# A change to a kernel

A Trainium2 kernel in raw Bass. Each change is traced through the code before it is run; then its result is given, and at the end why.

## The inputs

From the reference program:

~~~python
D_MODEL = 1024
BATCH = 1
SEQ = 512
DEPTH = 1
CTX_LEN = 256
GRID_W = 64
EPS = 1e-6
NEG_INF = -1e30
GDN_HEADS = 4
GDN_DK = 128
GDN_DV = 128
GDN_QKV = GDN_HEADS * (2 * GDN_DK + GDN_DV)
GDN_WIDTH = GDN_HEADS * GDN_DV
SHORT_CONV = 5
CHUNK = 64
ATT_HEADS = 8
ATT_KV_HEADS = 2
ATT_GROUP = ATT_HEADS // ATT_KV_HEADS
ATT_HD = 64
ATT_WIDTH = ATT_HEADS * ATT_HD
ATT_KV_WIDTH = ATT_KV_HEADS * ATT_HD
WINDOW = 128
ATT_BLOCK = 128
ROPE_BASE = 10000.0
AXIS_DIM = ATT_HD // 2
STATE_SIZES = (GDN_QKV, 2 * GDN_HEADS, 2 * GDN_HEADS, ATT_KV_WIDTH, ATT_KV_WIDTH)
REST_SIZES = (GDN_WIDTH, ATT_WIDTH, ATT_WIDTH, D_MODEL, D_MODEL)
N_STATE = GDN_QKV + 4 * GDN_HEADS + 2 * ATT_KV_WIDTH
N_IN = N_STATE + GDN_WIDTH + 2 * ATT_WIDTH + 2 * D_MODEL
DEPTH_2 = 2
PLE_DIM = 256
D_MIX = D_MODEL
MLA_HEADS = 8
MLA_NOPE = 64
MLA_ROPE = 32
MLA_V = 64
Q_LORA = 256
KV_LORA = 128
DIL_HEADS = 8
DIL_HEAD_DIM = 64
DIL_CONFIGS = ((128, 1), (512, 4), (2048, 16))
D_FF = 2816
NEG = -1e30
def setup_inputs(seed=0):
    out = dict(first_inputs(seed))
    for name, value in second_inputs(seed + 1).items():
        if name != "x":
            out[name + "_2"] = value
    return out
def setup_inputs(seed=0):
    import zlib
    import numpy as np
    out = dict(_drawn_inputs(seed))
    spreads = {}
    factors = {'ctx': 2.717,
     'norm_w': 8.0,
     'b_mod': 5.661,
     'a_log': 2.91,
     'gdn_norm_w': 26.702,
     'q_norm_w': 8.0,
     'k_norm_w': 8.0,
     'sink': 8.0,
     'q_norm_2': 58.76,
     'kv_norm_2': 29.912,
     'group_out_norm_2': 26.24,
     'norm_gains_2': 5.724}
    for name, (base, spread) in spreads.items():
        noise = np.random.default_rng([zlib.crc32(name.encode()), seed]).standard_normal(out[name].shape)
        drawn = base * np.exp(spread * noise) if base else spread * noise
        out[name] = jnp.asarray(drawn.astype(out[name].dtype))
    for name, factor in factors.items():
        out[name] = (out[name] * factor).astype(out[name].dtype)
    return out
~~~

## The kernel

This version passes the check below. Parts that the changes do not touch are left out, as marked.

~~~python
import itertools
import math
from contextlib import ExitStack, contextmanager
import concourse.bass as bass
import numpy as np
from concourse import mybir
F32 = mybir.dt.float32
F32R = mybir.dt.float32r
I32 = mybir.dt.int32
ALU = mybir.AluOpType
ACT = mybir.ActivationFunctionType
AX = mybir.AxisListType.X
P = 128
D = 1024
KD = D // P
SEQ = 512
CTX = 256
TOK = SEQ + CTX
EPS = 1e-6
NEG = -1e30
HEADS = 4
QKV_TILES = 12
TAPS = 5
CHUNK = 128
NCH = TOK // CHUNK
XCH = SEQ // CHUNK
LEVELS = 7
# ... lines 28 to 62 left out
        self.kit, self.at = kit, kit.space + unit * self.UNIT
# ... lines 64 to 68 left out
class Kit:
    SEMS = 39
    def __init__(self, nc, ctx, dram):
# ... lines 72 to 76 left out
        self.residual = ctx.enter_context(nc.sbuf_tensor("residual", [P, KD, SEQ], F32))
# ... lines 78 to 80 left out
        self.w_split = ctx.enter_context(nc.semaphore("w_split"))
# ... lines 82 to 117 left out
    def w_make_hi(self, eng, g):
        if g >= N_GRANULES:
            return
        slot = g % RAW
        eng.wait_ge(self.w_landed[slot], (g - slot) * (16 // RAW) + 16)
        if g >= self.split:
            eng.wait_ge(self.w_used, g - self.split + 1)
        eng.activation(self.w_hi[:, g % self.split].rearrange("p k n -> p (k n)"), self.w_raw[:, slot],
                       ACT.Copy).then_inc(self.w_hi_ready, 1)
    def w_make_lo(self, eng, g):
        if g >= N_GRANULES:
            return
        eng.wait_ge(self.w_hi_ready, g + 1)
        eng.tensor_tensor(self.w_lo[:, g % self.split].rearrange("p k n -> p (k n)"), self.w_raw[:, g % RAW],
                          self.w_hi[:, g % self.split].rearrange("p k n -> p (k n)").bitcast(F32),
                          ALU.subtract).then_inc(self.w_split, 1)
# ... lines 134 to 138 left out
        last = eng.activation(self.w_hi[:, g % self.split].rearrange("p k n -> p (k n)")[:, c], self.w_raw[:, slot, c], ACT.Copy)
# ... lines 140 to 145 left out
        last = eng.tensor_tensor(self.w_lo[:, g % self.split].rearrange("p k n -> p (k n)")[:, c], self.w_raw[:, g % RAW, c],
                                 self.w_hi[:, g % self.split].rearrange("p k n -> p (k n)")[:, c].bitcast(F32), ALU.subtract)
# ... lines 148 to 175 left out
def idle_products(kit, pe, bank, count):
    for _ in range(count):
        pe.matmul(kit.banks[bank][:, 0:HALF], kit.square("ones"), kit.squares[:, 0:2, :].rearrange("p a n -> p (a n)"),
                  start=True, stop=True)
class Normed:
    def __init__(self, kit, sem, buf, src, tiles, gain, rstd, hi, lo, shift=None, offset=None):
        self.buf, self.src, self.tiles, self.gain, self.rstd, self.offset = buf, src, tiles, gain, rstd, offset
        self.hi, self.lo, self.shift = hi, lo, shift
        self.scaled, self.rounded, self.rested = sem("scaled"), sem("rounded"), sem("rested")
    def dve_part(self, dve, first=0, last=None, behind=None):
        last = self.tiles if last is None else last
        def rest(t):
            dve.wait_ge(self.rounded, t + 1)
            if self.shift is None:
                dve.tensor_tensor(self.lo(t), self.buf[:, t % 2], self.hi(t).bitcast(F32),
                                  ALU.subtract).then_inc(self.rested, 1)
            else:
                dve.scalar_tensor_tensor(self.lo(t), self.buf[:, t % 2], self.shift(t), self.hi(t).bitcast(F32), ALU.add,
                                         ALU.subtract).then_inc(self.rested, 1)
        for t in range(first, last):
            if t >= 2:
                dve.wait_ge(self.rested, t - 1)
            if self.offset is not None:
                dve.tensor_scalar(self.buf[:, t % 2], self.src(t), self.gain(t), self.offset(t), ALU.mult,
                                  ALU.add).then_inc(self.scaled, 1)
            elif self.gain(t) is None:
                dve.tensor_tensor(self.buf[:, t % 2], self.src(t), self.rstd(t), ALU.mult).then_inc(self.scaled, 1)
            else:
                dve.scalar_tensor_tensor(self.buf[:, t % 2], self.src(t), self.gain(t), self.rstd(t), ALU.mult,
                                         ALU.mult).then_inc(self.scaled, 1)
            if behind and t in behind:
                behind[t]()
            if t > first:
                rest(t - 1)
        rest(last - 1)
    def act_part(self, act, first=0, last=None):
        last = self.tiles if last is None else last
        for t in range(first, last):
            act.wait_ge(self.scaled, t + 1)
            if self.shift is None:
                act.activation(self.hi(t), self.buf[:, t % 2], ACT.Copy).then_inc(self.rounded, 1)
            else:
                act.activation(self.hi(t), self.buf[:, t % 2], ACT.Identity, bias=self.shift(t)).then_inc(self.rounded, 1)
# ... lines 219 to 227 left out
        self.kit, self.g0, self.gain, self.delta_gain, self.leave = kit, g0, gain, delta_gain, leave
# ... lines 229 to 239 left out
        kit, x = self.kit, self.kit.residual
# ... lines 241 to 290 left out
        half, second = divmod(batch, 2)
# ... lines 292 to 301 left out
        kit, (half, t) = self.kit, divmod(n, KD)
# ... lines 303 to 307 left out
        last = matmul3(pe, kit.banks[self.FIRST_BANKS[m]][:, c], kit.w_tile(self.g0 + m, t),
                       (self.hi[:, t, c], self.lo[:, t, c]), t == 0, t == KD - 1)
# ... lines 310 to 329 left out
        kit, leave = self.kit, self.leave
# ... lines 331 to 340 left out
        for half in range(2):
# ... lines 342 to 361 left out
        kit, leave = self.kit, self.leave
# ... lines 363 to 373 left out
class Exit:
# ... lines 375 to 377 left out
        self.kit, self.factor, self.ends, self.full = kit, factor, ends, KD - len(ends)
# ... lines 379 to 388 left out
    def act_squares(self, act, half):
        for t, src, ready in self.ends:
            act.wait_ge(*self.out_added(t - 2))
            act.wait_ge(*ready(half))
            act.activation(self.sq[:, t % 2, cols(half)], src(half), ACT.Square).then_inc(self.out_squared.sem, 1)
# ... lines 394 to 429 left out
class Last:
    def __init__(self, kit, delta_gain, leave):
        self.kit, self.delta_gain, self.leave = kit, delta_gain, leave
# ... lines 433 to 436 left out
        for half in range(2):
# ... lines 438 to 445 left out
    def act(self, act):
        for half in range(2):
# ... lines 448 to 450 left out
            self.leave.act_squares(act, half)
# ... lines 452 to 454 left out
    def dve(self, dve):
        kit, x = self.kit, self.kit.residual
        for half in range(2):
# ... lines 458 to 464 left out
            for t in range(KD):
                if half:
                    dve.wait_ge(*self.added(t + 1))
                dve.scalar_tensor_tensor(self.buf[:, t], self.leave.source(t, half), self.delta_gain(t),
# ... lines 469 to 477 stand in the diff
            add(KD - 1)
def chain(kit, sublayers):
# ... lines 480 to 500 left out
def beside_gemm(eng, make, g0, k_tiles, tiles, body, beside_first=None, beside_second=None):
    granules = tiles * k_tiles // GK
    make(eng, g0)
    t = 0
    for g in range(granules):
# ... lines 506 to 511 left out
        while g > 0 and t < tiles and (t + 1) * k_tiles <= g * GK:
            body(t)
            t += 1
    for t in range(t, tiles):
# ... lines 516 to 522 left out
        self.kit, self.pos_int, self.pos, self.ang, self.turns, self.half = kit, pos_int, pos, ang, turns, half
# ... lines 524 to 536 left out
        kit, step, n = self.kit, self.step, 0
# ... lines 538 to 575 left out
def spread_columns(kit, pe, columns, blocks, bank=1):
    for b in range(blocks):
        last = pe.matmul(kit.banks[bank][:, b * P:(b + 1) * P], columns[:, b:b + 1].to_broadcast([P, P]),
                         kit.square("ident"), start=True, stop=True)
    return last
class Scales:
    def __init__(self, kit, sem, name, src, width, total, sq, root, columns, out, bank):
        self.kit, self.src, self.width, self.blocks, self.bank = kit, src, width, width // P, bank
        self.total, self.sq, self.root, self.columns, self.out = total, sq, root, columns, out
        self.loaded, self.squared, self.added, self.summed, self.rooted, self.inverted, self.spread, self.copied = (
            sem(f"{name}_{n}") for n in ("loaded", "squared", "added", "summed", "rooted", "inverted", "spread", "copied"))
    def act_squares(self, act, first=0, last=KD):
        if first == 0:
            act.wait_ge(self.loaded, 16)
        for t in range(first, last):
            if t >= 3:
                act.wait_ge(self.added, t - 2)
            act.activation(self.total if t == 0 else self.sq[t % 2], self.src[:, t], ACT.Square).then_inc(self.squared, 1)
    def dve_add(self, dve, t):
        dve.wait_ge(self.squared, t + 1)
        if t >= 2:
            dve.wait_ge(self.added, t - 1)
        dve.tensor_tensor(self.total, self.total, self.sq[t % 2], ALU.add).then_inc(self.added, 1)
# ... lines 599 to 608 left out
    def dve_inverse(self, dve):
        dve.wait_ge(self.rooted, 1)
        dve.reciprocal(self.columns[:, 0:self.blocks], self.root[:, 0:self.blocks]).then_inc(self.inverted, 1)
    def pe_spread(self, pe):
        pe.wait_ge(self.inverted, 1)
        spread_columns(self.kit, pe, self.columns, self.blocks, self.bank + 1).then_inc(self.spread, 1)
# ... lines 615 to 621 left out
class Modulation:
    def __init__(self, kit, sem, name, g0, parts, bank, rows, turned_pair):
        self.kit, self.g0, self.parts, self.bank, self.rows, self.pair = kit, g0, parts, bank, rows, turned_pair
# ... lines 625 to 627 left out
        kit, g = self.kit, self.g0 + n
# ... lines 629 to 646 left out
    def dve_biased(self, dve, mod, first):
        dve.wait_ge(self.turned, 1)
        bias = self.kit.par("b_mod").rearrange("p (a k) -> p a k", a=3)
        for j in range(self.parts):
            src = self.pair[:, 2 * j * P:2 * (j + 1) * P].rearrange("p (c q w) -> p q c w", c=2, q=4)[:, :, :, 0:2]
            dve.tensor_tensor(mod[:, j].rearrange("p (q c) w -> p q c w", c=2), src,
                              bias[:, first + j].rearrange("p (q c) -> p q c", c=2)[:, :, :, None].to_broadcast([P, 4, 2, 2]),
                              ALU.add).then_inc(self.biased, 1)
        dve.wait_ge(self.biased, self.parts)
def opening(kit, ctx_in, rstd_x, rstd_ctx, rstd_columns, spare, scaled_x):
    g0 = kit.take(16)
    q, k, v, qb, zb = spare
    with ExitStack() as ctx:
# ... lines 660 to 662 left out
        with stage(kit) as (block, sem):
            small_loaded, squares_loaded, pos_loaded = sem("small_loaded"), sem("squares_loaded"), sem("pos_loaded")
            cleared, c_ready = sem("cleared"), sem("c_ready")
            of_x = Scales(kit, sem, "x", kit.residual, SEQ, k[:, 0, 0:SEQ], (k[:, 1, 0:SEQ], k[:, 2, 0:SEQ]), roots[:, 0],
                          rstd_columns, rstd_x, 4)
            of_ctx = Scales(kit, sem, "ctx", ctx_in, CTX, v[:, 0, 0:CTX], (v[:, 1, 0:CTX], v[:, 2, 0:CTX]), roots[:, 1],
# ... lines 669 to 673 left out
            def _(sp):
# ... lines 675 to 678 left out
                sp.dma_start(kit.residual[:, :, :], kit.dram["x"]).then_inc(of_x.loaded, 16)
# ... lines 680 to 682 left out
                sp.dma_start(ctx_in[:, :, :], kit.dram["ctx"]).then_inc(of_ctx.loaded, 16)
# ... lines 684 to 694 left out
            def _(act):
                act.wait_ge(small_loaded, 16)
                act.wait_ge(cleared, 1)
                act.activation(kit.c_wide[:, :, 0:2], kit.par("c").rearrange("p (k w) -> p k w", w=2),
                               ACT.Silu).then_inc(c_ready, 1)
                for i in range(2):
# ... lines 701 to 713 stand in the diff
                for n in range(16):
                    modulated.pe_granule(pe, n)
                    if n == 7:
                        pe.wait_ge(squares_loaded, 16)
# ... lines 718 to 726 stand in the diff
                idle_products(kit, pe, 4, 4)
            @block.vector
            def _(dve):
# ... lines 730 to 733 left out
                    next(steps)
                for t in range(1, KD):
                    of_x.dve_add(dve, t)
# ... lines 737 to 750 stand in the diff
                dve.scalar_tensor_tensor(kit.gain[:, :, :], mod[:, 1], 1.0, norm_w, ALU.add, ALU.mult)
def project_state(kit, h_x, h_ctx, q, k, v, plain, normed, spare):
    nc, g0 = kit.nc, kit.granule
    tiles = QKV_TILES + 3
    kit.granule += tiles
    padded, conv = spare
    with ExitStack() as ctx:
        with stage(kit) as (block, sem):
            drained, cleared = sem("drained"), sem("cleared")
            of_x, of_ctx = normed(sem)
# ... lines 761 to 764 left out
            def _(sp):
                fetch_ahead(kit, sp, g0, tiles)
# ... lines 767 to 770 left out
            def _(pe):
                def product(t, n, w):
                    x_bank, c_bank = banks(t)
                    if t == 0:
                        pe.wait_ge(of_x.rested, n + 1)
                    if t == HEADS:
                        pe.wait_ge(of_ctx.rested, n + 1)
                    last = matmul3(pe, x_bank[:, :], w, [a[:, n] for a in h_x], n == 0, n == KD - 1)
# ... lines 779 to 789 stand in the diff
                    if t >= 4:
                        pe.wait_ge(drained, t - 3)
                    pe.wait_ge(kit.w_split, g0 + t + 1)
                    for n in range(KD):
                        last = product(t, n, kit.w_tile(g0 + t, n))
                    last.then_inc(kit.w_used, 1)
            @block.scalar
            def _(act):
                def silu(t):
                    act.wait_ge(conv_ready, t + 1)
                    c = conv[:, t % 2]
                    if t < HEADS:
                        act.activation(q[:, t], c[:, 0:SEQ], ACT.Silu).then_inc(silu_done, 1)
                    else:
                        dst = (k if t < 2 * HEADS else v)[:, t % HEADS]
                        act.activation(dst[:, 0:SEQ], c[:, 0:SEQ], ACT.Silu)
                        act.activation(dst[:, SEQ:TOK], c[:, SEQ + 4:SEQ + 4 + CTX], ACT.Silu).then_inc(silu_done, 1)
                def body(t):
                    act.wait_ge(kit.w_used, g0 + t + 1)
                    x_bank, c_bank = banks(t)
                    if t < QKV_TILES:
# ... lines 811 to 815 left out
                        if t >= HEADS:
                            act.activation(padded[:, t % 2, SEQ + 6:SEQ + 6 + CTX], c_bank[:, 0:CTX],
                                           ACT.Copy).then_inc(padded_ready, 1)
                            act.wait_ge(padded_ready, 2 * t + 2 - HEADS)
# ... lines 820 to 822 left out
                    else:
                        dst = plain[t - QKV_TILES]
                        act.activation(dst[:, 0:SEQ], x_bank[:, :], ACT.Copy)
# ... lines 826 to 833 stand in the diff
                    if 3 <= t + 2 < tiles:
                        kit.w_make_hi(act, g0 + t + 2)
                    if t < HEADS - 1:
                        of_ctx.act_part(act, 3 * t, min(3 * t + 3, KD))
                    body(t)
            @block.vector
            def _(dve):
                def body(t):
                    if t >= QKV_TILES:
                        return
                    dve.wait_ge(padded_ready, t + 1 if t < HEADS else 2 * t + 2 - HEADS)
                    if t >= 2:
                        dve.wait_ge(silu_done, t - 1)
                    width = SEQ if t < HEADS else SEQ + 4 + CTX
# ... lines 848 to 850 left out
                    for j in range(1, TAPS):
                        dve.wait_ge(tap_done, t * (TAPS - 1) + j)
# ... lines 853 to 862 stand in the diff
                    body(t)
def heads_and_gates(kit, h, raw, tokens, heads, tables, loads, gate_cols, g):
# ... lines 865 to 870 left out
    g0 = kit.take(TILES + KD)
    gain_q, gain_k = kit.par("q_norm_w"), kit.par("k_norm_w")
    halves = ((0, SEQ), (SEQ, TOK))
    items = ([(ka[:, a:b], 2, gain_k) for a, b in halves] + [(q[:, t], 1, P ** -0.5) for t in range(HEADS)]
             + [(k[:, t, a:b], 1, 1.0) for t in range(HEADS) for a, b in halves] + [(qb[:, t], 2, gain_q) for t in range(4)])
# ... lines 876 to 882 left out
    with ExitStack() as ctx:
# ... lines 884 to 889 left out
        with stage(kit) as (block, sem):
# ... lines 891 to 909 left out
            over_chunks = lambda x: x[:, None, :].to_broadcast([P, NCH, 8])
# ... lines 911 to 929 left out
            def _(pe):
# ... lines 931 to 959 left out
                def sums(i):
                    b, n = batch(i), ROWS[batch(i)]
                    first, last = batches[b]
                    columns = single[:, 11 - first_row(i):23 - first_row(i)] if b == 1 else paired[:, 6 - first_row(i):6 - first_row(i) + n]
# ... lines 964 to 1058 left out
            def _(act):
# ... lines 1060 to 1064 left out
                def roots(b, mean_over):
                    first, last = batches[b]
# ... lines 1067 to 1366 left out
def delta_inverse(kit, q, k, gate_cols, levels, inverse, attend, q_dec):
    beta, big_g = gate_cols[0], gate_cols[1]
    nc = kit.nc
    H, STEPS = 64, LEVELS - 1
    with ExitStack() as ctx:
# ... lines 1372 to 1374 left out
        u_mat, t_mat, beta_far = sb("u", [P, 2, 2, 4 * H]), sb("t", [P, 2, 2, 4 * H]), sb("beta_far", [P, NCH, HEADS])
        heads = lambda x: x.rearrange("p (h n) -> p h n", h=HEADS)
        column = lambda x, width: x[:, :, None].to_broadcast([P, HEADS, width])
        square = lambda x: x[:, None, :].to_broadcast([P, HEADS, x.shape[1]])
        head_slices = [slice(h * P, (h + 1) * P) for h in range(HEADS)]
        small_slices = [slice(h * H, (h + 1) * H) for h in range(HEADS)]
        ident = kit.square("ident")
        small_ident = levels[:, 0, STEPS]
        upper, under = slice(0, H), slice(H, P)
        far_in, far_out = (under, upper), (upper, under)
        DIRECTIONS = range(2)
        with stage(kit) as (block, sem):
            levels_loaded = sem("levels_loaded")
            two = lambda name: [sem(name + "0"), sem(name + "1")]
            g_rows, differed, clipped, exps, q_exps = two("g_rows"), two("differed"), two("clipped"), two("exps"), two("q_exps")
# ... lines 1390 to 1395 left out
            @block.sync
            def _(sp):
# ... lines 1398 to 1440 stand in the diff
                    u, t = u_mat[:, c % 2], t_mat[:, c % 2]
                    for l in range(LEVELS):
                        for d in DIRECTIONS:
                            if l < STEPS:
                                pe.wait_ge(b_ready[d], STEPS * c + l + 1)
                                b = b_mat[:, d, (STEPS * c + l) % 2]
                            if l == 0:
                                if c:
                                    pe.wait_ge(x_ready[d], STEPS * c)
                                last = blocks(bank[4 + d], b, lambda rows, hs: small_ident[rows])
                            elif l < STEPS:
                                pe.wait_ge(u_ready[d], STEPS * c + l)
                                last = blocks(bank[4 + d], b, lambda rows, hs: u[rows, d, hs])
                            else:
                                pe.wait_ge(u_ready[d], STEPS * c + l)
                                pe.wait_ge(far_ready, c + 1)
                                for hs in small_slices:
# ... lines 1458 to 1463 stand in the diff
                            pe.wait_ge(x_ready[d], STEPS * c + l)
                            pe.wait_ge(t_ready[d], STEPS * c + l)
# ... lines 1466 to 1470 left out
                            if l < STEPS:
                                blocks(bank[6 + d], t[:, d], lambda rows, hs: x_mat[rows, d, hs]).then_inc(u_summed[d], 1)
                                blocks(bank[2 + d], x_mat[:, d], lambda rows, hs: t[rows, d, hs]).then_inc(t_summed[d], 1)
                            else:
                                rows = far_out[d]
                                for hs in small_slices:
# ... lines 1477 to 1483 stand in the diff
                    dve.wait_ge(g_rows[d], c + 1)
                    if c:
                        dve.wait_ge(exps[d], 2 * c)
                        dve.wait_ge(attend_ready[d], min(c, XCH))
                    dve.tensor_tensor(heads(low[:, d]), heads(bank[d][:, :]), column(big_g[:, d, c], P),
                                      ALU.subtract).then_inc(differed[d], 1)
                def strengths(c, d):
                    dve.wait_ge(kk_ready, c + 1)
                    dve.wait_ge(exps[d], 2 * c + 1)
                    if c >= 2:
                        dve.wait_ge(b_ready[d], STEPS * (c - 1))
                        dve.wait_ge(x_summed[d], LEVELS * (c - 1))
                    raw, faded = heads(raw_bank(c, 0)), heads(near[:, d])
                    for rows, columns in ((upper, upper), (under, under)):
                        dve.tensor_tensor(heads(a_mat[:, c % 2, d])[rows], raw[rows, :, columns], faded[rows, :, columns], ALU.mult)
                    rows, columns = far_in[d], far_out[d]
                    dve.tensor_tensor(heads(a_far[:, c % 2])[rows], raw[rows, :, columns], faded[rows, :, columns],
                                      ALU.mult).then_inc(a_raw[d], 1)
                def prepare(c, l):
                    if c == NCH:
                        return
                    if l in (1, 2):
                        differences(c, l - 1)
                    for d in DIRECTIONS:
                        if l == 4:
                            strengths(c, d)
                        if l == 5 and c < XCH:
                            dve.wait_ge(kq_ready, c + 1)
                            dve.wait_ge(exps[d], 2 * c + 2)
                            dve.tensor_tensor(low[:, d], raw_bank(c, 1), low[:, d], ALU.mult).then_inc(attend_raw[d], 1)
                for d in DIRECTIONS:
                    dve.tensor_copy(beta_far[far_in[d]], beta[far_in[d], d]).then_inc(far_beta, 1)
                for l in (1, 2, 4, 5):
                    prepare(0, l)
# ... lines 1518 to 1533 stand in the diff
                                dve.tensor_tensor(t[:, d], t[:, d], bank[2 + d][:, 0:4 * H], ALU.subtract).then_inc(t_ready[d], 1)
                        prepare(c + 1, l)
                        if c == 0 and l in (2, 3):
                            d = l - 2
                            corner = inverse[far_in[d], d].rearrange("p c (h n) -> p c h n", h=HEADS)[:, :, :, far_out[d]]
# ... lines 1539 to 1558 stand in the diff
                for d in DIRECTIONS:
                    act.wait_ge(clipped[d], 1)
                    act.activation(near[:, d], near[:, d], ACT.Exp, scale=-1.0).then_inc(exps[d], 1)
                for d in DIRECTIONS:
                    act.activation(low[:, d], low[:, d], ACT.Relu, scale=-1.0).then_inc(clipped[d], 1)
                for d in DIRECTIONS:
                    act.wait_ge(clipped[d], 2)
                    act.activation(low[:, d], low[:, d], ACT.Exp, scale=-1.0).then_inc(exps[d], 1)
                for d in DIRECTIONS:
                    act.activation(q_dec[:, d, 0], bank[d][:, :], ACT.Exp).then_inc(q_exps[d], 1)
                for c in range(NCH):
                    for l in range(1, LEVELS):
                        for d in DIRECTIONS:
                            act.wait_ge(x_summed[d], LEVELS * c + l + 1)
                            if l > 1:
                                act.wait_ge(t_summed[d], (STEPS - 1) * c + l - 1)
                            elif c:
                                act.wait_ge(u_summed[d], STEPS * c)
                            rows = slice(0, P) if l < STEPS else far_out[d]
                            act.activation(x_mat[rows, d], bank[4 + d][rows, 0:4 * H], ACT.Copy).then_inc(x_ready[d], 1)
                        prepare(c + 1, l)
                    for d in DIRECTIONS:
                        whole = heads(inverse[:, d, c])
                        act.wait_ge(u_ready[d], STEPS * (c + 1))
                        for rows in (upper, under):
                            act.activation(whole[rows, :, rows], heads(u_mat[:, c % 2, d])[rows], ACT.Copy)
                    for d in DIRECTIONS:
                        act.wait_ge(u_summed[d], STEPS * (c + 1))
                        rows, columns = far_out[d], far_in[d]
                        act.activation(heads(inverse[:, d, c])[rows, :, columns], heads(bank[6 + d][:, 0:4 * H])[rows], ACT.Copy,
                                       scale=-1.0).then_inc(placed[d], 1)
            @block.gpsimd
            def _(pool):
                pool.wait_ge(levels_loaded, 16)
                def weigh(c):
                    for d in DIRECTIONS:
# ... lines 1595 to 1602 left out
                for c in range(NCH):
                    for l in range(STEPS):
                        n = STEPS * c + l
                        for d in DIRECTIONS:
                            pool.wait_ge(a_ready[d], c + 1)
                            if n >= 2:
                                pool.wait_ge(x_summed[d], LEVELS * ((n - 2) // STEPS) + (n - 2) % STEPS + 1)
                            if l == 2:
                                pool.wait_ge(t_ready[d], STEPS * c + 1)
# ... lines 1612 to 1615 left out
                        if l == 1 and c < XCH:
# ... lines 1617 to 1620 left out
                        if l == 3 and c < XCH:
                            for d in DIRECTIONS:
# ... lines 1623 to 1625 left out
                    if c + 1 < NCH:
                        weigh(c + 1)
                        weigh_far(c + 1)
def delta_scan(kit, k, k_tok, v_tok, gate_cols, inverse, attend, q_dec, o):
    beta, _, _, beta_exp_g, exp_rest, exp_last = gate_cols
    order = ((4, 5, 0, 1, 2, 3), (5, 4, 3, 2, 1, 0))
    with ExitStack() as ctx:
# ... lines 1633 to 1637 left out
        heads = lambda x: x.rearrange("p (h n) -> p h n", h=HEADS)
        column = lambda x, d, c: x[:, d, c][:, :, None].to_broadcast([P, HEADS, P])
        with stage(kit) as (block, sem):
# ... lines 1641 to 1710 left out
            def _(dve):
                for s in range(NCH):
# ... lines 1713 to 1739 left out
                    for d in range(2):
                        c = order[d][s]
                        dve.wait_ge(out_summed[d], s - 1)
                        dve.wait_ge(out_ready, XCH)
# ... lines 1744 to 1760 left out
def closing(kit, o, yb, rstd_columns):
    GATES, RING, OUT = 20, 6, KD
    PAIRS = (3, 1, 2, 0)
    g0 = kit.take(GATES + KD + OUT)
    g1 = g0 + GATES
    g2 = g1 + KD
    with ExitStack() as ctx:
# ... lines 1768 to 1775 left out
        with stage(kit) as (block, sem):
# ... lines 1777 to 1790 left out
            def _(pe):
# ... lines 1792 to 1799 left out
                spread_columns(kit, pe, rstd_columns, XCH, 7).then_inc(spread, 1)
# ... lines 1801 to 1827 left out
                for u in range(KD):
                    if u == 0:
                        pe.wait_ge(rooted, HEADS)
# ... lines 1831 to 1835 left out
                    for which, (hi, lo, ready) in enumerate(((ya_hi, ya_lo, a_rested), (yb_hi, yb_lo, b_rested))):
                        for k in range(4):
                            if u == 0:
                                pe.wait_ge(ready, k + 1)
# ... lines 1840 to 2029 left out
        self.kit, self.g0 = kit, kit.take(self.GRANULES)
# ... lines 2031 to 2037 left out
        self.exit = Exit(kit, 0.5, [(KD - 1, self.last_half, lambda half: (kit.w_used, self.g1 + 3 * KD) if half else
                                     self.half_done(1))])
        self.exit.source = lambda t, half: self.last_half(half) if t == KD - 1 else kit.delta[:, t, cols(half)]
        self.exit.makes, self.exit.third_at = 1, 1
# ... lines 2042 to 2049 left out
        kit, (hi, lo) = self.kit, self.kit.h
# ... lines 2051 to 2080 left out
        for half in range(2):
# ... lines 2082 to 2093 left out
        kit, g0, g1 = self.kit, self.g0, self.g1
# ... lines 2095 to 2120 left out
        kit, g0, g1 = self.kit, self.g0, self.g1
# ... lines 2122 to 2158 left out
class Mixer:
# ... lines 2160 to 2170 left out
        self.kit, self.layer, self.b, self.made, self.leave = kit, layer, b, leave.makes, leave
        self.g0, self.u0, self.v0, self.o0 = kit.take(self.TILES), kit.take(3), kit.take(4), kit.take(KD)
# ... lines 2173 to 2192 left out
        self.exit = Exit(kit, 1, [(t, lambda half, t=t: self.last_half(t, half), lambda half, t=t: (
            kit.w_used, self.o0 + t + 1) if half else self.half_done(2)) for t in (KD - 2, KD - 1)])
        self.exit.source = lambda t, half: self.last_half(t, half) if t >= self.full else kit.delta[:, t, cols(half)]
        self.exit.makes, self.exit.third_at = 2, -1
# ... lines 2197 to 2222 left out
    def swap(self, sp, r):
        src, _, rows, _, ready = self.rope_job(r)
        sp.wait_ge(*ready)
# ... lines 2226 to 2242 left out
        kit, b = self.kit, self.b
# ... lines 2244 to 2255 left out
    def pool(self, pool):
        kit, b = self.kit, self.b
# ... lines 2258 to 2261 left out
        for r in range(self.ROPES):
            src, _, _, table, ready = self.rope_job(r)
            pool.wait_ge(*ready)
# ... lines 2265 to 2275 left out
    def pe(self, pe):
        kit, b, h = self.kit, self.b, self.kit.h
        g0, u0, v0, o0 = self.g0, self.u0, self.v0, self.o0
# ... lines 2279 to 2307 left out
        for j in range(self.UPS):
# ... lines 2309 to 2324 left out
            if j in (2, 3):
                src, _, _, _, ready = self.rope_job(j + 4)
                pe.wait_ge(*ready)
# ... lines 2328 to 2431 left out
        for half in range(2):
# ... lines 2433 to 2444 left out
        kit, b, g0, o0 = self.kit, self.b, self.g0, self.o0
# ... lines 2446 to 2544 left out
        kit, b, g0, o0 = self.kit, self.b, self.g0, self.o0
# ... lines 2546 to 2676 left out
        self.ple, self.columns = ple, columns
        super().__init__(kit, 1, [(t, lambda half, t=t: kit.delta[:, t, cols(half)], lambda half, t=t: ple.gated(
            t + 1 + 2 * half)) for t in (KD - 2, KD - 1)])
# ... lines 2680 to 2723 left out
class Ple:
    EMB_BANKS = (0, 1, 4, 7)
    BANKS = {0: 0, 1: 1, 2: 7, 3: 3, 4: 0, 5: 1}
    def __init__(self, kit, layer, delta_gain, before, emb, sig):
        self.kit, self.before, self.e0, self.emb, self.sig = kit, before, kit.take(3), emb, sig
        self.g0, self.full = kit.take(KD), KD - 2
        self.entry = Entry(kit, self.g0, gains(kit, layer, 6), delta_gain, before.exit)
# ... lines 2731 to 2734 left out
        self.exit = GatedExit(kit, self, layer == LAYERS - 1)
# ... lines 2736 to 2739 left out
    def pool(self, pool):
        self.exit.pool(pool)
    def pe(self, pe):
        kit, (hi, lo), e0, g0 = self.kit, self.kit.h, self.e0, self.g0
        p_hi, p_lo = zip(kit.w_wide(e0 + 1, 0), kit.w_wide(e0 + 1, 1))
        pe.wait_ge(kit.w_split, e0 + 2)
        for t in range(KD):
# ... lines 2747 to 2761 left out
            if t == 0:
                self.before.exit.pe_sum(pe, 1)
# ... lines 2764 to 2792 left out
        for half in range(2):
            for t in (KD - 2, KD - 1):
# ... lines 2795 to 2797 left out
                for k in range(KD):
                    last = matmul3(pe, self.last_half(t, half), kit.w_tile(g0 + t, k),
                                   (hi[:, k, cols(half)], lo[:, k, cols(half)]), k == 0, k == KD - 1)
# ... lines 2801 to 2807 stand in the diff
    def act(self, act):
        kit, e0, g0, entry, leave = self.kit, self.e0, self.g0, self.entry, self.before.exit
        def drain(t):
            act.wait_ge(*{3: (kit.w_used, e0 + 1), KD - 1: (kit.w_used, e0 + 3)}.get(t, self.emb_done(t + (t < 3))))
            act.activation(self.emb[:, t], kit.banks[self.EMB_BANKS[t % 4]][:, :], ACT.Copy).then_inc(self.emb_drained.sem, 1)
        leave.act_squares(act, 0)
        leave.act_root(act, 0)
        kit.w_make_hi(act, e0 + 1)
# ... lines 2816 to 2819 left out
        leave.act_squares(act, 1)
        leave.act_root(act, 1)
        kit.w_make_hi(act, e0 + 2)
        for t in range(3, KD):
# ... lines 2824 to 2826 left out
            if t >= KD - 2:
                kit.w_make_hi(act, g0 + t - KD + 2)
# ... lines 2829 to 2832 left out
        kit.w_make_hi(act, g0 + 2)
        for t in range(KD):
# ... lines 2835 to 2839 left out
            if t == 4:
                kit.w_make_hi(act, g0 + 3)
# ... lines 2842 to 2845 left out
        for t in range(self.full):
            kit.w_make_hi(act, g0 + t + 4)
# ... lines 2848 to 2851 left out
            if t >= 1:
                act.wait_ge(*self.gated(t))
                self.exit.act_square(act, t - 1)
        act.wait_ge(*self.gated(self.full))
        self.exit.act_square(act, self.full - 1)
# ... lines 2857 to 2863 left out
        kit, c = self.kit, cols(half)
# ... lines 2865 to 2876 left out
    def dve(self, dve):
        kit, e0, g0, entry, leave = self.kit, self.e0, self.g0, self.entry, self.before.exit
        makes = {1: e0 + 1, 4: e0 + 2, KD: g0, KD + 1: g0 + 1, KD + 2: g0 + 2, KD + 7: g0 + 3}
        leave.dve_inverse(dve, 0)
        entry.dve_tiles(dve, {s: lambda g=g: kit.w_make_lo(dve, g) for s, g in makes.items()}, KD - 1)
# ... lines 2882 to 2905 left out
    kit.delta = Room(kit, DELTA_UNIT)("delta", [P, KD, SEQ])
    kit.rstd = Room(kit, RSTD_UNIT)("rstd", [P, SEQ])
    room = Room(kit, H_UNIT)
    kit.h = room("h_hi", [P, KD, SEQ], F32R), room("h_lo", [P, KD, SEQ], F32R)
    kit.split_ring(4, Room(kit, RING_UNIT))
    kit.exit_work = Room(kit, EXIT_UNIT)("exit_work", [P, 3, SEQ])
    kit.work = Room(kit, WORK_UNIT)("work", [P, 4, SEQ])
    arena = Room(kit, ARENA_UNIT)
    kit.a = arena("a_hi", [P, FT, SEQ], F32R), arena("a_lo", [P, FT, SEQ], F32R)
# ... lines 2915 to 2933 left out
        kit = Kit(nc, ctx, dram)
# ... lines 2935 to 2960 left out
def pack_weights(x):
# ... lines 2962 to 2965 left out
    def columns(w, width=P):
# ... lines 2967 to 3002 left out
        half = lambda a: blocks_of(np.ascontiguousarray(a).reshape(a.shape[0], -1)).reshape(4, P, P)
# ... lines 3004 to 3091 left out
~~~

## The check

Each version is built for the chip and then run in the instruction-level simulator with its race detector on. The run must end, and the outputs must be finite and agree with the reference within bounds. A version can fail by a data race, a semaphore race, a deadlock, NaN or inf, wrong values, a read of memory that it has not written, or a refusal by the build. The simulator fills memory that was never written with NaN and refuses most reads of bytes that still belong to an earlier tile.

## Change 1, to the kernel above

~~~diff
--- before.py
+++ after.py
@@ -469,9 +469,9 @@
                                          self.leave.spread_of(half), ALU.mult, ALU.mult).then_inc(self.scaled.sem, 1)
                 if t >= 1:
                     add(t - 1)
-                if half == 0 and t == 1:
+                if half == 0 and t == 2:
                     self.leave.dve_late_scale(dve)
-                if half == 0 and t == 2:
+                if half == 0 and t == 3:
                     self.leave.dve_late_gate(dve)
                 if half == 0 and t == 6:
                     self.leave.dve_inverse(dve, 1)
@@ -701,13 +701,12 @@
                     rope.act_sines(act, i)
                 of_x.act_squares(act)
                 of_x.act_root(act)
-                of_ctx.act_squares(act, 0, 5)
+                of_ctx.act_squares(act)
                 of_x.act_copy(act)
-                of_ctx.act_squares(act, 5)
                 of_ctx.act_root(act)
+                kit.w_make_hi(act, g0 + 16)
                 of_ctx.act_copy(act)
                 modulated.act_rows(act)
-                kit.w_make_hi(act, g0 + 16)
             @block.tensor
             def _(pe):
                 pe.wait_ge(c_ready, 1)
@@ -718,9 +717,9 @@
                         of_x.pe_sums(pe)
                     if n == 9:
                         of_x.pe_spread(pe)
-                    if n == 12:
+                    if n == 11:
                         of_ctx.pe_sums(pe)
-                    if n == 14:
+                    if n == 13:
                         of_ctx.pe_spread(pe)
                 idle_products(kit, pe, 4, 2)
                 modulated.pe_turn(pe)
@@ -737,14 +736,13 @@
                     if t in (2, 4):
                         next(steps)
                 of_x.dve_inverse(dve)
-                for t in range(1, 5):
+                for t in range(1, KD):
                     of_ctx.dve_add(dve, t)
                 for t in range(KD):
                     of_x.dve_scaled(dve, t, scaled_x(t))
-                    if t < 3:
-                        of_ctx.dve_add(dve, t + 5)
-                    if t == 5:
+                    if t == 3:
                         of_ctx.dve_inverse(dve)
+                kit.w_make_lo(dve, g0 + 16)
                 modulated.dve_biased(dve, mod, 0)
                 dve.tensor_copy(kit.shift[:, :, :], mod[:, 0])
                 norm_w = kit.par("norm_w")[:, :, None].to_broadcast([P, KD, 2])
@@ -779,11 +777,13 @@
                     if t >= HEADS:
                         last = matmul3(pe, c_bank[:, 0:CTX], w, [a[:, n] for a in h_ctx], n == 0, n == KD - 1)
                     return last
-                idle_products(kit, pe, 7, 6)
-                for t, n in [(0, 0), (0, 1), (1, 0), (1, 1)] + [(t, n) for n in range(2, KD) for t in range(2)]:
+                idle_products(kit, pe, 7, 5)
+                for n, t in itertools.product(range(KD), range(2)):
                     if n == 0:
                         pe.wait_ge(kit.w_split, g0 + t + 1)
                     last = product(t, n, kit.w_tile(g0 + t, n))
+                    if (n, t) == (0, 0):
+                        idle_products(kit, pe, 7, 2)
                     if n == KD - 1:
                         last.then_inc(kit.w_used, 1)
                 for t in range(2, tiles):
@@ -826,8 +826,9 @@
                         act.activation(dst[:, SEQ:TOK], c_bank[:, 0:CTX], ACT.Copy).then_inc(drained, 1)
                     if 1 <= t <= QKV_TILES:
                         silu(t - 1)
+                of_x.act_part(act, 0, 1)
                 kit.w_make_hi(act, g0 + 1)
-                of_x.act_part(act, 0, 5)
+                of_x.act_part(act, 1, 5)
                 kit.w_make_hi(act, g0 + 2)
                 of_x.act_part(act, 5)
                 for t in range(tiles):
@@ -853,10 +854,9 @@
                         tap = dve.scalar_tensor_tensor(dst, src[:, j:j + width], taps[:, j:j + 1], dst,
                                                        ALU.mult, ALU.add)
                         tap.then_inc(tap_done if j < TAPS - 1 else conv_ready, 1)
-                kit.w_make_lo(dve, g0)
-                of_x.dve_part(dve, 0, KD, {2: lambda: kit.w_make_lo(dve, g0 + 1), 6: lambda: kit.w_make_lo(dve, g0 + 2)})
+                of_x.dve_part(dve, 0, KD, {2: lambda: kit.w_make_lo(dve, g0 + 1)})
                 for t in range(tiles):
-                    if 3 <= t + 2 < tiles:
+                    if t + 2 < tiles:
                         kit.w_make_lo(dve, g0 + t + 2)
                     if t < HEADS - 1:
                         of_ctx.dve_part(dve, 3 * t, min(3 * t + 3, KD))
@@ -1398,43 +1398,50 @@
                 sp.dma_start(levels[:, :, :, :], kit.dram["levels"]).then_inc(levels_loaded, 16)
             @block.tensor
             def _(pe):
-                def g_row(c, d):
-                    if c:
+                def g_row(c, d, first=0, behind=HEADS):
+                    if c and first == 0:
                         pe.wait_ge(q_exps[d], min(c, XCH))
                         for e in DIRECTIONS:
                             if d == 0:
                                 pe.wait_ge(a_raw[e], c)
                             else:
                                 pe.wait_ge(attend_raw[e], min(c, XCH))
-                    for h in range(HEADS):
+                    for h in range(first, behind):
                         last = pe.matmul(bank[d][:, head_slices[h]], big_g[:, d, c, h:h + 1].to_broadcast([P, P]), ident,
                                          start=True, stop=True)
-                    last.then_inc(g_rows[d], 1)
-                def k_products(c, d):
+                    if behind == HEADS:
+                        last.then_inc(g_rows[d], 1)
+                def k_products(c, d, first=0, behind=HEADS):
                     other, ready = ((k, kk_ready), (q, kq_ready))[d]
-                    if c:
+                    if c and first == 0:
                         pe.wait_ge(differed[d], c + 1)
                         pe.wait_ge(q_exps[d], min(c + 1, XCH))
                     tok = slice(c * P, (c + 1) * P)
-                    for h in range(HEADS):
+                    for h in range(first, behind):
                         last = pe.matmul(raw_bank(c, d)[:, head_slices[h]], k[:, h, tok], other[:, h, tok], start=True, stop=True)
-                    last.then_inc(ready, 1)
+                    if behind == HEADS:
+                        last.then_inc(ready, 1)
                 def prepare(c, l):
                     if c == NCH:
                         return
+                    if l == 0:
+                        g_row(c, 0)
                     if l == 1:
-                        g_row(c, 0)
-                        g_row(c, 1)
+                        g_row(c, 1, 0, 2)
+                    if l == 2:
+                        g_row(c, 1, 2, HEADS)
                     if l == 3:
-                        k_products(c, 0)
-                    if l == 4 and c < XCH:
+                        k_products(c, 0, 0, 2)
+                    if l == 4:
+                        k_products(c, 0, 2, HEADS)
+                    if l == 5 and c < XCH:
                         k_products(c, 1)
                 def blocks(out, stationary, moving):
                     for hs in small_slices:
                         for rows in (upper, under):
                             last = pe.matmul(out[rows, hs], stationary[rows, hs], moving(rows, hs), start=True, stop=True)
                     return last
-                for l in (1, 3, 4):
+                for l in range(STEPS):
                     prepare(0, l)
                 idle_products(kit, pe, 2, 8)
                 for c in range(NCH):
@@ -1458,6 +1465,7 @@
                                     last = pe.matmul(bank[4 + d][far_out[d], hs], a_far[far_in[d], c % 2, hs],
                                                      u[far_in[d], d, hs], start=True, stop=True)
                             last.then_inc(x_summed[d], 1)
+                        prepare(c + 1, l)
                         for d in DIRECTIONS:
                             if l == 0:
                                 continue
@@ -1477,7 +1485,6 @@
                                     last = pe.matmul(bank[6 + d][rows, hs], t[rows, d, hs], x_mat[rows, d, hs], start=True,
                                                      stop=True)
                                 last.then_inc(u_summed[d], 1)
-                        prepare(c + 1, l)
             @block.vector
             def _(dve):
                 def differences(c, d):
@@ -1518,16 +1525,18 @@
                 for c in range(NCH):
                     u, t = u_mat[:, c % 2], t_mat[:, c % 2]
                     for l in range(STEPS):
-                        for d in DIRECTIONS:
-                            if l == 0:
+                        if l == 0:
+                            for d in DIRECTIONS:
                                 dve.wait_ge(x_summed[d], LEVELS * c + 1)
                                 if c >= 2:
                                     dve.wait_ge(placed[d], c - 1)
                                 dve.tensor_tensor(heads(u[:, d]), square(small_ident), heads(bank[4 + d][:, 0:4 * H]),
                                                   ALU.subtract).then_inc(u_ready[d], 1)
+                            for d in DIRECTIONS:
                                 dve.tensor_tensor(heads(t[:, d]), square(small_ident), heads(b_mat[:, d, STEPS * c % 2]),
                                                   ALU.subtract).then_inc(t_ready[d], 1)
-                            else:
+                        for d in DIRECTIONS:
+                            if l:
                                 dve.wait_ge(u_summed[d], STEPS * c + l)
                                 dve.tensor_tensor(u[:, d], u[:, d], bank[6 + d][:, 0:4 * H], ALU.subtract).then_inc(u_ready[d], 1)
                                 dve.wait_ge(t_summed[d], (STEPS - 1) * c + l)
@@ -1539,20 +1548,31 @@
                             dve.memset(corner, 0.0)
             @block.scalar
             def _(act):
-                def prepare(c, l):
-                    if c == NCH or l not in (2, 3):
-                        return
-                    d = l - 2
+                def clip(c, d):
                     act.wait_ge(differed[d], c + 1)
                     if c:
                         act.wait_ge(a_raw[d], c)
                     act.activation(near[:, d], low[:, d], ACT.Relu).then_inc(clipped[d], 1)
                     act.activation(low[:, d], low[:, d], ACT.Relu, scale=-1.0).then_inc(clipped[d], 1)
+                def q_fade(c, d):
                     if c < XCH:
                         act.activation(q_dec[:, d, c], bank[d][:, :], ACT.Exp).then_inc(q_exps[d], 1)
+                def fade(c, d):
                     for i, x in enumerate((near, low)):
                         act.wait_ge(clipped[d], 2 * c + i + 1)
                         act.activation(x[:, d], x[:, d], ACT.Exp, scale=-1.0).then_inc(exps[d], 1)
+                def prepare(c, l):
+                    if c == NCH:
+                        return
+                    if l == 2:
+                        clip(c, 0)
+                        q_fade(c, 0)
+                    if l == 3:
+                        fade(c, 0)
+                        clip(c, 1)
+                    if l == 4:
+                        fade(c, 1)
+                        q_fade(c, 1)
                 for d in DIRECTIONS:
                     act.wait_ge(differed[d], 1)
                     act.activation(near[:, d], low[:, d], ACT.Relu).then_inc(clipped[d], 1)
@@ -2801,7 +2821,7 @@
                     if half == 1 and t == KD - 2 and k == 5:
                         pe.wait_ge(*self.sig_scaled(4))
                         self.exit.pe_sum(pe, 0)
-                    if self.exit.columns and half == 1 and t == KD - 1 and k == 2:
+                    if self.exit.columns and half == 1 and t == KD - 1 and k == 0:
                         self.exit.pe_spread(pe, 0)
                 last.then_inc(kit.w_used if half else self.half_done.sem, 1)
         pe.wait_ge(*self.sig_scaled(self.full))
~~~

### Trace

1. The hunks in order.
 - `Last.dve`: late scale and late gate each move one tile later.
 - Opening scalar: all eight ctx squares precede `of_x.act_copy`; `w_make_hi(g0+16)` precedes `of_ctx.act_copy`.
 - Opening PE: ctx sums move from n=12 to 11, ctx spread from 14 to 13.
 - Opening vector: ctx adds 1..7 come before the x scaling, `of_ctx.dve_inverse` goes to t=3, and `w_make_lo(g0+16)` is new there.
 - `project_state` PE: product order becomes n outer, t inner, with idle products in bank 7.
 - `project_state` scalar: `act_part(0,1)` goes first. Vector: lo of g0 leaves, lo of g0+2 goes into the loop at t=0.
 - `delta_inverse` PE: `g_row` and `k_products` are split by head and `prepare` moves before the u/t products (banks 0, 1, `raw_bank`).
 - `delta_inverse` vector: both u starts come before both t starts. Scalar: clip, q_fade and fade are spread over l=2,3,4.
 - `Ple.pe`: `pe_spread` moves from k=2 to k=0.

2. `Last.dve`: could a tile between the old and new places need the late work? Printed lines show only `source(t, half)` and `spread_of(half)`. The bodies of `dve_late_scale` and `dve_late_gate` are left out. Both still precede `dve_inverse(dve, 1)` at t=6 and all of half 1.

3. Opening, ctx adds. Can scalar and vector block each other? ACT square t=3 waits `added >= 1`; DVE add t=1 waits `squared >= 2`, from squares t=0 and 1, already issued. The last square, t=7, waits `added >= 5`, given by adds 1..5, which need squares up to 5. The vector reaches these adds after `of_x.dve_inverse`, whose `rooted` comes from `of_x.act_root`, earlier on ACT. No cycle exists. Slot reuse holds: square t writes `sq[t % 2]`, last read by add t-2, and t-2 is the waited value.

4. Opening, inverse at t=3. It waits for ctx `rooted`, hence ctx sums at PE n=11. ACT reaches ctx root after `of_x.act_copy`, which needs the x spread at n=9, which needs the x inverse, issued earlier on DVE. PE at n=13 waits for the ctx inverse; its producer needs PE only up to n=11. That chain runs forward.

5. Opening, weight granule. Project's g0 equals opening's g0+16 since `kit.take(16)` precedes it. ACT's hi waits `w_used >= g - split + 1`; with a split of 4 that is g0+13, met when PE finishes n=12, and PE at n=11 needs only squares and adds already issued. PE n=13 needs the ctx inverse, whose root precedes the hi on ACT. DVE's lo waits `w_hi_ready >= g + 1`, then `dve_biased` waits `turned`, fed by `act_rows`, which comes after the hi and never waits on this lo in printed code. How `w_split` is counted for the sixteen modulation granules, and the SP waits on it, are left out. The printed wait on the full count g+1 makes the lo follow all earlier hi increments.

6. `project_state` granules. Who makes lo(g0) now? Opening does, once, so `w_split` stands at g0+1 by the printed count. Then `behind[2]` makes g0+1, and loop trips t=0, 1 make g0+2, g0+3; the last, t=tiles-3, makes g0+tiles-1. No number is missing or doubled. ACT makes hi g0+1 and g0+2 before its loop and g0+3 at t=1, matching.

7. Can PE at (n=0,t=1) hang on `w_split >= g0+2`? DVE issues scaled 0, scaled 1, rest(0), scaled 2, lo(g0+1). rest(0) waits `rounded >= 1`, from `act_part(0,1)`. scaled 2 waits `rested >= 1`, given. The lo waits for hi g0+1, next on ACT, which waits for nothing from this PE stage. Both release. With t inner, t=0 waits `rested >= n + 1` before t=1 uses the same tile, so the unguarded t=1 read is ordered; n=7 gives `w_used` for t=0 then t=1.

8. The idle products in the middle of the two groups write bank 7. `start=True` clears bits only in the bank written, as the Trainium skill's PSUM page says. `banks(t)` is left out; t=0 and 1 do not use `c_bank`, and their x banks were already live beside bank 7's earlier use only in sequence, so exact separation rests on unseen numbering. The four-deep drain wait `drained, t - 3` suggests four x banks.

9. `delta_inverse`, first chunk. `range(STEPS)` gives l=0..5: row 0, row 1 in halves, kk in halves, kq. Increments still come once, on the last head. For c=0 neither helper waits, and instruction order is the old order, whatever bank `raw_bank(0, d)` names. Its definition is left out.

10. Bank 0 in a middle trip, c=1 making chunk 2. `g_row(2,0)` at l=0 waits `q_exps[0] >= 2` and `a_raw[0], a_raw[1] >= 2`, covering the exp read and both `strengths(1, d)` reads. `k_products(2,0)` at l=3 waits `differed[0] >= 3`, `q_exps[0] >= 3`: the new row's two readers. The l=4 half needs no repeat, because readers wait for `kk_ready`.

11. Bank 1, same trip. `g_row(2,1)` first half waits `q_exps[1] >= 2` and both `attend_raw >= 2`; the second follows in queue order and only then comes `g_rows[1]`. `k_products(2,1)` at l=5 waits `differed[1] >= 3`, `q_exps[1] >= 3`. ACT's late `q_fade(2,1)` at l=4 thus still precedes the overwrite.

12. Last chunks: does saturation at XCH=4 expose bank 1? `g_row(5,1)` waits only counts of 4, while `differences(4,1)` read bank 1. But `g_row(5,0)` just before waited `a_raw[1] >= 5`; `strengths(4,1)` waited `exps[1] >= 9`, from fade after clip, which waited `differed[1] >= 5`. The read is behind it.

13. Is there a cycle for chunk c+1? DVE l=1 needs `g_rows[0]`, issued at PE l=0. ACT l=2 clip 0 needs that difference and gives `q_exps[0]`. PE l=3 needs those, not DVE l=3. DVE l=2 needs `g_rows[1]`, PE l=2, ahead of the u/t products. ACT l=3 clip 1 needs DVE l=2. ACT l=4 gives `exps[1]` and `q_exps[1]`; DVE l=4 strengths waits `exps[1]` plus `kk_ready` from PE l=4. PE l=5 waits `q_exps[1]`, from ACT l=4, which needs `x_summed` at l=4 and t sums of l=3, both earlier on PE. DVE l=5 attend needs `kq_ready`, issued before the l=5 sums. All these edges point backward in l or stay within one l. Pool's attend lines are partly left out, but their needs precede these trips.

14. `near`/`low` reuse: clip(c,1) waits `a_raw[1] >= c` before rewriting `near[:, 1]`; `low` is rewritten only after `attend_ready` and `exps >= 2 * c` in `differences`. Fade waits `clipped >= 2c+1` and `2c+2`, both incremented. The single counters keep their order per direction.

15. u before t: t reads `b_mat` slot 0 for chunk c; Pool's overwrite at l=2 waits `t_ready[d] >= STEPS * c + 1`, still signalled after the read. `t_mat` reuse is behind `placed`, now waited for both directions first.

16. `Ple`: between k=0 and k=2 of the last tile PE issues no increment, so no new cycle arises from waiting sooner. The sum at t=KD-2, k=5 is still earlier, and an open group sees the same interruption.

17. Weighing: no printed line fails. The riskiest new access is `g_row(c+1, 0)` overwriting bank 0 at l=0, closed by `pe.wait_ge(a_raw[e], c)` with its `q_exps` wait. Residual doubt lies in the unseen `w_split` bookkeeping during opening and the late helpers. The forecast is a pass.

Verdict before the run: it passes the check (chance of passing: 82 in 100).

### Result

The version failed with a semaphore race.

~~~text
SemaphoreRace: DVE (I-417) increments semaphore 183:w_split from 16 to 17 and is not ordered after SP (I-94)'s wait for it >= 16, which can be met by Pool (I-149) (incremented it to 16) and also by this update: on hardware the wait may pass after either.
~~~

## Trying a fix

The message says that DVE's update of `w_split` from 16 to 17 is ordered neither after SP's wait for 16 nor after Pool's increment to 16. The new `kit.w_make_lo(dve, g0 + 16)` in `opening` sets it off. It waits only for `w_hi_ready >= 17`, so DVE's increment may arrive before Pool's and stand in for it; SP's wait, likely guarding a raw slot, then passes early. Step 5 took a full count of hi for an order after every lo. DVE has to wait for `w_split >= g0 + 16`, which keeps the lo early. The moved `kit.w_make_hi(act, g0 + 16)` has the same slip: `w_used` does not cover the last hi parts, likely Pool's, so ACT needs the same wait on `w_hi_ready`.

~~~diff
--- before.py
+++ after.py
@@ -705,4 +705,5 @@
                 of_x.act_copy(act)
                 of_ctx.act_root(act)
+                act.wait_ge(kit.w_hi_ready, g0 + 16)
                 kit.w_make_hi(act, g0 + 16)
                 of_ctx.act_copy(act)
@@ -743,4 +744,5 @@
                     if t == 3:
                         of_ctx.dve_inverse(dve)
+                dve.wait_ge(kit.w_split, g0 + 16)
                 kit.w_make_lo(dve, g0 + 16)
                 modulated.dve_biased(dve, mod, 0)
~~~

DVE's seventeenth increment now follows all sixteen that SP's wait counts, and ACT's hi increment follows the first sixteen likewise. The new waits could close a cycle only if Pool's last modulation granules needed ACT's later ctx copy or rows, or DVE's later bias; PE's printed path to n=15 needs only earlier work of both. The unseen Pool body and a second fault hidden in `delta_inverse` remain as risks, so a pass is likely but not sure. Chance of passing: 80 in 100.

The patched version passed the check.

The run bears out the cure: `dve.wait_ge(kit.w_split, g0 + 16)` makes the order that the message found missing, though both waits ran together; the patched version was not run on a chip. The early lo stays, now behind Pool's increment to 16. The ACT wait is likely more order than needed: "has the same slip" is a guess at left-out Pool lines, no message names `w_hi_ready`, and no run tested that hunk alone. The printed code shows no other place to mend.

## Why change 1 failed

The rule behind the message: an increment that a wait did not count is safe when it is ordered after that wait, or after the increments that the wait counted. The update of `w_split` for `g0 + 16` had neither. Before the change the low part of that granule was made in `project_state`, in a later stage, so likely the stage boundary supplied the order.

On a chip, by the message's own words, "the wait may pass after either".

The trace in hindsight. Step 5 stopped at "The printed wait on the full count g+1 makes the lo follow all earlier hi increments", and asked nothing of the lo increments before it. Step 6 then wrote that `w_split` "stands at g0+1", a total, without asking whether its increments were ordered.

The printed DVE lines of the opening make no other low part after the x additions begin, while `modulated.pe_granule(pe, n)` is called for sixteen granules. That pointed to another engine as the maker, and so to a second writer of one counter. The old code was a further hint: it made the high part of `g0 + 16` in the opening but left its low part to `project_state`.

Step 5 also took a split of 4 for the opening, though no printed line of the opening calls `kit.split_ring(4, ...)`. Step 17 named the `w_split` bookkeeping as residual doubt but gave it little weight. Its "no printed line fails" was false: the new `kit.w_make_lo(dve, g0 + 16)` is printed, and its increment is the one that raced. Step 8's bank layout was a guess from a wait.

To carry over. When a change moves an increment of a running counter to an earlier stage or another engine, find which engine makes the preceding increments and what orders the moved one after them, or after each wait that counts only them; a wait on a different counter, such as `w_hi_ready`, need not order `w_split`.
